# A change to a kernel

A Trainium2 kernel in raw Bass. Each change is traced through the code before it is run; then its result is given, and at the end why.

## The inputs

From the reference program:

~~~python
D_MODEL = 2048
BATCH = 1
SEQ = 256
DEPTH = 1
MIX_WIDTH = D_MODEL
ATTN_WIDTH = MIX_WIDTH // 2
LRU_WIDTH = MIX_WIDTH - ATTN_WIDTH
HEAD_DIM = 64
N_Q_HEADS = ATTN_WIDTH // HEAD_DIM
N_KV_HEADS = 4
Q_PER_KV = N_Q_HEADS // N_KV_HEADS
WINDOW = 128
BLOCK = 128
ROPE_THETA = 10000.0
LRU_BLOCK = 64
N_LRU_BLOCKS = LRU_WIDTH // LRU_BLOCK
CONV_WIDTH = 4
CONV_PAD_LEFT = 2
CONV_PAD_RIGHT = CONV_WIDTH - 1 - CONV_PAD_LEFT
LRU_C = 8.0
PEER_HEADS = 8
PEER_QDIM = 256
PEER_HALF = PEER_QDIM // 2
N_KEYS = 128
N_EXPERTS = N_KEYS * N_KEYS
PEER_TOPK = 16
PEER_CHUNK = 128
EPS = 1e-6
NEG = -1e30
Q_COLS = N_Q_HEADS * HEAD_DIM
KV_COLS = N_KV_HEADS * HEAD_DIM
IN_COLS = Q_COLS + 2 * KV_COLS + 2 * LRU_WIDTH
DEPTH_2 = 2
N_A_LAYERS = DEPTH_2 // 2
N_B_LAYERS = DEPTH_2 - N_A_LAYERS
SSD_EXPAND = 2
SSD_D_INNER = SSD_EXPAND * D_MODEL
SSD_HEAD_DIM = 64
SSD_N_HEADS = SSD_D_INNER // SSD_HEAD_DIM
SSD_N_GROUPS = 8
SSD_HEADS_PER_GROUP = SSD_N_HEADS // SSD_N_GROUPS
def setup_inputs(seed=0):
    out = dict(first_inputs(seed))
    for name, value in second_inputs(seed + 1).items():
        if name != "x":
            out[name + "_2"] = value
    return out
def setup_inputs(seed=0):
    import zlib
    import numpy as np
    out = dict(_drawn_inputs(seed))
    spreads = {}
    factors = {'sink': 8.0,
     'fwd_ba': 8.0,
     'fwd_bx': 8.0,
     'bwd_ba': 8.0,
     'bwd_bx': 8.0,
     'g_attn_out': 4.927,
     'g_lru_out': 5.356,
     'g_ffn': 8.0,
     'ada_b_2': 6.647,
     'ln_g_2': 3.938,
     'ln_b_2': 4.016,
     'a_conv_b_2': 8.0,
     'a_D_2': 8.0,
     'a_norm_g_2': 8.0}
    for name, (base, spread) in spreads.items():
        noise = np.random.default_rng([zlib.crc32(name.encode()), seed]).standard_normal(out[name].shape)
        drawn = base * np.exp(spread * noise) if base else spread * noise
        out[name] = __import__('jax').numpy.asarray(drawn.astype(out[name].dtype))
    for name, factor in factors.items():
        out[name] = (out[name] * factor).astype(out[name].dtype)
    return out
~~~

## The kernel

This version passes the check below. Parts that the changes do not touch are left out, as marked.

~~~python
from contextlib import ExitStack
import numpy as np
import concourse.bass as bass
from concourse import mybir
ALU = mybir.AluOpType
ACT = mybir.ActivationFunctionType
AX = mybir.AxisListType
F32 = mybir.dt.float32
F32R = mybir.dt.float32r
BF16 = mybir.dt.bfloat16
U32 = mybir.dt.uint32
ds = bass.ds
P = 128
S = 256
TT = S // P
D = 2048
KC = D // P
# ... lines 18 to 25 left out
LC = LRU // P
# ... lines 27 to 90 left out
        self.eng, self.sem, self.n = eng, sem, 0
# ... lines 92 to 98 left out
    def wait(self, back=0):
# ... lines 100 to 111 left out
def build(nc, a, out):
    ctx = ExitStack()
    with ctx:
# ... lines 115 to 119 left out
        def sem(name):
            if name not in names:
                names[name] = ctx.enter_context(nc.semaphore(name))
            return names[name]
        PS = psum("PS", [P, 8, 512])
# ... lines 125 to 136 left out
        xt_hi = sb("xt_hi", [P, KC, S], F32R)
# ... lines 138 to 143 left out
        st_hi = sb("st_hi", [P, 2, S], F32R)
# ... lines 145 to 174 left out
        wbd = sb("wbd", [P, 4, LC, P], F32, gating)
# ... lines 176 to 298 left out
        xt_turned, xt_hi_done, xt_lo_done = sem("xt_turned"), sem("xt_hi_done"), sem("xt_lo_done")
# ... lines 300 to 342 left out
        def _(sp):
# ... lines 344 to 384 left out
        def _(pool):
            pool.memset(wbd[:, :, :, :], 0.0).then_inc(sem("bd_zero"), 1)
            pool.wait_ge(sem("bd_zero"), 1)
            pool.wait_ge(lo_done, 4)
            pool.dma_start(cw[:, :], a["cw"]).then_inc(sem("window_loaded"), 16)
            pool.dma_start(sinkb[:, :], a["sink"].partition_broadcast(P)).then_inc(sem("window_loaded"), 16)
            for kind in range(4):
                for half in range(2):
                    pool.dma_start(wbd[64 * half:64 * half + 64, kind, :, 64 * half:64 * half + 64],
                                   a["gate_w"][kind, half]).then_inc(sem("bd_loaded"), 16)
            def low(body, u):
                pool.wait_ge(hi_done, 4 * body + u + 1)
                pool.tensor_tensor(w_lo[:, u, :], raw[:, u, :], w_hi[:, u, :].bitcast(F32), ALU.subtract)\
                    .then_inc(lo_done, 1)
            def lows(name, start=0, end=None):
                if start == 0:
                    pool.wait_ge(lo_done, 4 * (FIRST_BODY[name] + 1))
                with pool.Fori(start, end or NB[name]) as j:
                    for u in range(4):
                        low(j + (FIRST_BODY[name] + 1), u)
            def load_row(n):
                pool.dma_start(decay_rows[:, n % 4, :], decay_kept[n].partition_broadcast(P))\
                    .then_inc(sem(f"decay_loaded{n % 4}"), 16)
            lows("gate")
            pool.wait_ge(sem("x1_done"), 1)
            pool.dma_start(skT, a["skT"]).then_inc(sem("keys_loaded"), 16)
            lows("up0", 0, POOL_BODIES)
            def ada_tile(stage, segment, k, q, slot, buffer):
                pool.wait_ge(sem(f"ada_used{slot}"), k + (ADA_LOADS[stage, slot] + 1))
                pool.dma_start(buffer[:, slot, :], a["ada_w"][3 * k + (48 * segment + q)])\
                    .then_inc(sem(f"ada_loaded{slot}"), 16)
            def ada_tiles(stage, k, buffer):
                for q in range(3):
                    ada_tile(stage, ADA_SEGMENT[stage], k, q, q, buffer)
            for quarter in range(1, QUARTERS):
                with pool.Fori(0, 16) as k:
                    for slot, segment in enumerate((0, 5)):
                        ada_tile(f"up{quarter}", segment, k, quarter - 1, slot, ada)
                down = f"down{quarter - 1 if quarter < 3 else 3}"
                with pool.Fori(0, 16) as k:
                    ada_tiles(down, k, ada)
            pool.wait_ge(sem("peer_added"), 2 * QUARTERS)
            pool.dma_start(row[:, :], a["rows"][0].partition_broadcast(P)).then_inc(sem("rows_loaded"), 16)
            pool.dma_start(w_dt[:, :, :], a["w_dt"]).then_inc(sem("w_dt_loaded"), 16)
            pool.dma_start(causal[:, :], a["causal"]).then_inc(sem("w_dt_loaded"), 16)
            lows("xbc", 0, 14)
            pool.wait_ge(sem("decay_stored"), 16)
            for n in range(4):
                load_row(n)
            lows("xbc", 14)
            pool.wait_ge(sem("mod_done"), 6)
            ada_tiles("z", 0, ada_z)
            for n in range(4, SHEADS + 6):
                if n < SHEADS:
                    pool.wait_ge(sem("decays_read"), n - 3)
                    load_row(n)
                if n >= 6 and (n - 6) % 4 < 3 and (n - 6) // 4 < 15:
                    q = (n - 6) % 4
                    ada_tile("z", ADA_SEGMENT["z"], (n - 6) // 4 + 1, q, q, ada_z)
            pool.wait_ge(sem("sums_out"), SG)
            ada_tiles("a_out", 0, ada_a)
            pool.wait_ge(sem("gates_out"), 1)
            pool.dma_start(gates_kept.rearrange("n (c p) -> c n p", p=P), gate_t[:, :, :]).then_inc(sem("gates_stored"), 16)
            pool.wait_ge(sem("gates_stored"), 16)
            pool.dma_start(a_gate[:, :], gates_kept[0].partition_broadcast(P)).then_inc(sem("gate_loaded"), 16)
            with pool.Fori(1, 16) as k:
                ada_tiles("a_out", k, ada_a)
            pool.wait_ge(sem("ln_moments"), 1)
            for r in range(2):
                pool.dma_start(a_rows[:, r, :], a["rows"][1 + r].partition_broadcast(P)).then_inc(sem("rows_loaded"), 16)
            pool.dma_start(cd[:, :], a["cd"]).then_inc(sem("distances_loaded"), 16)
            with pool.Fori(0, 16) as k:
                ada_tiles("kv2", k, ada_k)
            pool.wait_ge(tile_used, 4 * FIRST_BODY["b_out"])
            pool.dma_start(gate_row[:, :], gates_kept[1].partition_broadcast(P)).then_inc(sem("gate_loaded"), 16)
            pool.wait_ge(sem("head_product"), DH)
            for r in range(2):
                pool.dma_start(last_rows[:, r, :], a["rows"][3 + r].partition_broadcast(P))\
                    .then_inc(sem("rows_loaded"), 16)
        @block.tensor
        def _(pe):
            def three(o, w_h, w_l, x_h, x_l, start, stop):
# ... lines 467 to 472 stand in the diff
                    pe.wait_ge(lo_done, 4 * j + (4 * FIRST_BODY[name] + u + 1))
                    for k in range(8):
                        w = slice(k * P, k * P + P)
                        last = three(o, w_hi[:, u, w], w_lo[:, u, w],
                                     source[0][:, 8 * h + k, :], source[1][:, 8 * h + k, :],
                                     h == 0 and k == 0, h == 1 and k == 7)
                    last.then_inc(tile_used, 1)
            def channel_blocks(name, free, before):
                with pe.Fori(0, NB[name]) as j:
                    for b in range(2):
                        pe.wait_ge(free, 2 * j + before + b + 1)
                        block_product(name, j, b, PS[:, b, 0:S])
            def turned_blocks(name, free, before, n, between=()):
                for h in range(2):
                    pe.wait_ge(lo_done, 4 * FIRST_BODY[name] + h + 1)
                    for k in range(8):
                        pe.wait_ge(xt_lo_done, KC * n + max(8 * h + k, 8) + 1)
                        w = slice(k * P, k * P + P)
                        last = three(PS[:, 0, 0:S], w_hi[:, h, w], w_lo[:, h, w],
                                     xt_hi[:, 8 * h + k, :], xt_lo[:, 8 * h + k, :],
                                     h == 0 and k == 0, h == 1 and k == 7)
                    last.then_inc(tile_used, 1)
                pe.wait_ge(free, before + 2)
                block_product(name, 0, 1, PS[:, 1, 0:S])
                start = 1
                for end, work in between:
                    if end > start:
                        with pe.Fori(start, end) as j:
                            for b in range(2):
                                pe.wait_ge(free, 2 * j + before + b + 1)
                                block_product(name, j, b, PS[:, b, 0:S])
                    work()
                    start = end
                with pe.Fori(start, NB[name]) as j:
                    for b in range(2):
                        pe.wait_ge(free, 2 * j + before + b + 1)
                        block_product(name, j, b, PS[:, b, 0:S])
            def step_product():
                pe.wait_ge(sem("w_dt_split"), 2)
                for k in range(KC):
                    last = three(PS[0:SHEADS, 2, 0:S], w_dt_hi[:, k, :], w_dt_lo[:, k, :], xt_hi[:, k, :], xt_lo[:, k, :],
                                 k == 0, k == KC - 1)
                last.then_inc(sem("dt_product"), 1)
            def token_columns(tiles, body0, bank0, kpt, after=None, source=(xt_hi, xt_lo)):
                n = 16 // kpt
                for i in range(n):
                    pe.wait_ge(lo_done, tiles + (body0 * 4 + i + 1))
                    for kk in range(kpt):
                        k = i * kpt + kk
                        for tt in range(TT):
                            for g in range(2 // kpt):
                                c = (kk if kpt == 2 else g) * 512
                                o = PS[:, bank0 + tt * (2 // kpt) + g, :]
                                t = slice(tt * P, tt * P + P)
                                u = i % 4
                                pe.matmul(o, source[0][:, k, t], w_hi[:, u, c:c + 512], start=k == 0, stop=False)
                                pe.matmul(o, source[1][:, k, t], w_hi[:, u, c:c + 512], start=False, stop=False)
                                last = pe.matmul(o, source[0][:, k, t], w_lo[:, u, c:c + 512],
                                                 start=False, stop=k == KC - 1)
                    last.then_inc(tile_used, 1)
                    if after:
                        after(i)
            def turn(n, by=None):
                for c in range(KC):
# ... lines 537 to 542 stand in the diff
                        o, x = PS[:, c % 8, tt * P:tt * P + P], X[:, tt, c * P:c * P + P]
                        if by:
                            last = pe.matmul(o, x, by(tt), start=True, stop=True)
# ... lines 546 to 551 stand in the diff
            pe.wait_ge(sem("diag_done"), 1)
            turn(0, lambda tt: diag[:, tt, :])
            turned_blocks("rec", dve_free, DVE_BLOCKS["rec"], 0)
            pe.wait_ge(sem("bd_loaded"), 128)
            def gate_unit(n):
                kind, pair = GATE_UNITS[n]
                pe.wait_ge(dve_free, 2 + DVE_BLOCKS["rec"] + 2 * pair + 2)
                if n >= 2:
                    pe.wait_ge(sem("unit_read"), n - 1)
                for c in range(2):
                    last = pe.matmul(PS[:, 6 + n % 2, c * S:c * S + S], wbd[:, kind, 2 * pair + c, :],
                                     convT[:, 2 * pair + c, :], start=True, stop=True)
                last.then_inc(sem("unit_done"), 1)
            def gate_units(tile):
                if tile < 8:
                    gate_unit(2 * tile)
                    gate_unit(2 * tile + 1)
            token_columns(0, FIRST_BODY["q"], 2, 1, after=gate_units)
            token_columns(0, FIRST_BODY["kv"], 0, 2)
            steps = [(tt, g) for tt in range(TT) for g in range(NKV)]
            def gate_half(s):
                b, h = divmod(s, 2)
                if h == 0 and b < 2:
                    pe.wait_ge(sem("q_out"), 2)
                elif h == 0:
                    pe.wait_ge(act_free, ACT_BLOCKS["gate"] + b + 1)
                pe.wait_ge(lo_done, 4 * FIRST_BODY["gate"] + s + 1)
                for k in range(8):
                    w = slice(k * P, k * P + P)
                    last = three(PS[:, 2 + b % 2, 0:S], w_hi[:, s % 4, w], w_lo[:, s % 4, w],
                                 xt_hi[:, 8 * h + k, :], xt_lo[:, 8 * h + k, :], h == 0 and k == 0, h == 1 and k == 7)
                last.then_inc(tile_used, 1)
            def turn_heads():
                pe.wait_ge(sem("q_out"), 2)
                pe.wait_ge(sem("unit_read"), 16)
                pe.wait_ge(sem("rope_done"), 1)
                for tt in range(TT):
                    for c in range(QC // P):
                        pe.transpose(PS[:, 4 + c // 2, (c % 2) * S + tt * P:(c % 2) * S + tt * P + P],
                                     qn[:, tt, c * P:c * P + P], ident)
                    for g in range(NKV):
                        last = pe.transpose(PS[:, g // 2, (g % 2) * S + tt * P:(g % 2) * S + tt * P + P],
                                            kdup[:, tt, g, :, :].rearrange("p a d -> p (a d)"), ident)
                last.then_inc(sem("qk_turned"), 1)
            def scores(n):
                tt, g = steps[n]
                if n:
                    pe.wait_ge(sem("scores_read"), n)
                else:
                    pe.wait_ge(sem("qkT_done"), 2)
                for i in range(2):
                    for par in range(2):
                        h = slice(64 * par, 64 * par + 64)
                        last = pe.matmul(PS[:, par, i * S:i * S + S],
                                         qT[h, 2 * g + i, tt * P:tt * P + P], kT[h, g, :], start=True, stop=True)
                last.then_inc(sem("scores_done"), 1)
            def turn_probs(n):
                pe.wait_ge(sem("probs_done"), n + 1)
                if n:
                    pe.wait_ge(sem("pT_done"), n)
                for i in range(4):
                    for kc in range(2):
                        last = pe.transpose(PS[:, 4 + i // 2, ((i % 2) * 2 + kc) * P:((i % 2) * 2 + kc + 1) * P],
                                            pr[:, i, kc * P:kc * P + P], ident)
                last.then_inc(sem("p_turned"), 1)
            def values(n):
                tt, g = steps[n]
                pe.wait_ge(sem("pT_done"), n + 1)
                if n:
                    pe.wait_ge(sem("attn_out"), n)
                for i in range(4):
                    for kc in range(2):
                        last = pe.matmul(PS[:, 6, i * HD:i * HD + HD], pT[:, 2 * i + kc, :],
                                         kvn[:, kc, NKV * HD + g * HD:NKV * HD + g * HD + HD],
                                         start=kc == 0, stop=kc == 1, skip_group_check=True)
                last.then_inc(sem("pv_done"), 1)
            for s in range(16):
                gate_half(s)
                if s == 2:
                    turn_heads()
                if s in VALUES_AT:
                    values(VALUES_AT.index(s))
                if s in TURN_AT:
# ... lines 635 to 642 stand in the diff
                pe.wait_ge(sem("lru_squared"), 1)
                for c in range(LC):
                    last = pe.matmul(PS[:, 7, 0:S], ones, rr[:, 1, c, :], start=c == 0, stop=c == LC - 1)
                last.then_inc(sem("lru_summed"), 1)
            def out_tile(t, rows=range(TT)):
                half, m = t // 16, t % 16
                pe.wait_ge(lo_done, 4 * FIRST_BODY["w_out"] + t + 1)
                if half == 0:
                    pe.wait_ge(sem("y_low"), m + 1)
                for tt in rows:
                    for g in range(2):
                        o = PS[:, 4 * half + 2 * tt + g, :]
                        t_, c = slice(tt * P, tt * P + P), slice(g * 512, g * 512 + 512)
                        pe.matmul(o, y_hi[:, m, t_], w_hi[:, t % 4, c], start=m == 0, stop=False,
                                  skip_group_check=True)
                        pe.matmul(o, y_lo[:, m, t_], w_hi[:, t % 4, c], start=False, stop=False,
                                  skip_group_check=True)
# ... lines 660 to 665 stand in the diff
                    last = pe.matmul(PS[:, 4 + c // 2, (c % 2) * S + tt * P:(c % 2) * S + tt * P + P],
                                     yn[:, tt, c * P:c * P + P], diag[:, tt, :], start=True, stop=True)
                if c % 2:
                    last.then_inc(sem("y_turned"), 1)
            pe.wait_ge(act_free, 2 + ACT_BLOCKS["gate"] + 8)
            pe.wait_ge(sem("scores_read"), 8)
            for t in range(30):
                if t == 16:
                    pe.wait_ge(sem("lru_root"), 1)
                out_tile(t).then_inc(tile_used, 1)
                if t == 4:
                    recurrent_sum()
            out_tile(30, (0,))
# ... lines 679 to 684 stand in the diff
            turned_blocks("w_pq", act_free, ACT_BLOCKS["w_pq"], 1)
            pe.wait_ge(sem("keys_loaded"), 16)
            def score_keys(tt):
                if tt == 0:
                    pe.wait_ge(act_free, 2 + ACT_BLOCKS["w_pq"] + 16)
                else:
                    pe.wait_ge(sem("scores_out"), 1)
                for i in range(2 * PH):
                    last = pe.matmul(PS[:, 4 - 2 * tt + i // 4, (i % 4) * NK:(i % 4 + 1) * NK],
                                     pqT[:, i, tt * P:tt * P + P], skT[:, i, :], start=True, stop=True)
                last.then_inc(sem("keys_scored"), 1)
            def up_body(name, j):
                for b in range(2):
                    pe.wait_ge(act_free, 2 * j + (ACT_BLOCKS[name] + b + 1))
                    block_product(name, j, b, PS[:, b, 0:S])
            for b in range(2):
                pe.wait_ge(act_free, ACT_BLOCKS["up0"] + b + 1)
                block_product("up0", 0, b, PS[:, b, 0:S])
                score_keys(b)
            with pe.Fori(1, 12) as j:
                up_body("up0", j)
            pe.wait_ge(sem("slots_done"), 1)
            pe.wait_ge(sem("scores_out"), 2)
            for what in range(3):
                for tt in range(TT):
                    last = pe.transpose(PS[:, 2 + what, tt * P:tt * P + P],
                                        slots[:, what, tt * PH:(tt + 1) * PH, :].rearrange("p h k -> p (h k)"), ident)
            last.then_inc(sem("slots_turned"), 1)
            with pe.Fori(12, 16) as j:
                up_body("up0", j)
            pe.wait_ge(sem("route_over"), 2)
            pe.sem_inc(sem("gates_spread"), 2)
            def spread_parts(n, n_before, r, bank):
                pe.wait_ge(sem("hot_done"), 2 * n + (2 * n_before + 2))
                pe.wait_ge(sem("gates_applied"), n + (n_before + 1))
                for t in range(8):
                    o = PS[:, bank + t // 4, (t % 4) * P:(t % 4) * P + 3 * EB]
                    last = pe.matmul(o, hot1[:, r, t // 2, :, t % 2], hot2_gate[:, r, :, t // 2, :, t % 2],
                                     start=True, stop=True, skip_group_check=True)
                last.then_inc(sem("gates_spread"), 1)
            def ada_sum(stage, count, acc):
                for q in range(count):
                    pe.wait_ge(sem(f"ada_used{q}"), ADA_LOADS[stage, q] + 17)
                for q in range(count):
                    for c in range(4):
                        last = pe.matmul(PS[:, 7, 4 * q + c:4 * q + c + 1], acc[:, q, c * P:c * P + P],
                                         ones[:, 0:1], start=True, stop=True, skip_group_check=True)
                last.then_inc(sem("ada_summed"), 1)
            def up_stage(quarter, n_before):
                up = f"up{quarter}"
                if quarter > 1:
                    pe.wait_ge(sem("peer_added"), 2 * quarter - 3)
                def spread_body(j, added=0):
                    for b in range(2):
                        if b and added:
                            pe.wait_ge(sem("peer_added"), added)
                        spread_parts(2 * j + b, n_before, b, 2 + 2 * b)
                        pe.wait_ge(act_free, 2 * j + (ACT_BLOCKS[up] + b + 1))
                        block_product(up, j, b, PS[:, b, 0:S])
                spread_body(0, 2 * quarter - 2)
                if quarter > 1:
                    pe.wait_ge(sem("peer_added"), 2 * quarter - 2)
                    ada_sum(f"down{quarter - 2}", 3, acc_down)
                with pe.Fori(1, 16) as j:
                    spread_body(j)
            def down_tile(name, j, u, half, start=False, stop=False, last_block=None, rows=(1, 0)):
                pe.wait_ge(lo_done, 4 * (j + FIRST_BODY[name]) + u + 1)
                pe.wait_ge(stage_lo_done, 4 * j + (CHUNKS[name] + u + 1))
                for tt in rows:
                    if tt == 0 and last_block:
                        pe.wait_ge(act_free, last_block)
                    for g in range(2):
                        o = PS[:, 4 * half + 2 * tt + g, :]
                        t, c = slice(tt * P, tt * P + P), slice(g * 512, g * 512 + 512)
                        pe.matmul(o, st(st_hi, st2_hi, u)[:, t], w_hi[:, u, c], start=start, stop=False,
                                  skip_group_check=True)
                        pe.matmul(o, st(st_lo, st2_lo, u)[:, t], w_hi[:, u, c], start=False, stop=False,
                                  skip_group_check=True)
                        last = pe.matmul(o, st(st_hi, st2_hi, u)[:, t], w_lo[:, u, c], start=False, stop=stop,
                                         skip_group_check=True)
                return last
            def down_stage(quarter, n_before, spreading, sums):
                down = f"down{quarter}"
                if quarter:
                    pe.wait_ge(sem("peer_added"), 2 * quarter - 1)
                pe.wait_ge(sem("gates_applied"), 2 + EB * (quarter + 1))
                def body(j, half, **at_end):
                    for u in range(4):
                        if spreading and u in ((0, 1) if half == 0 else (1, 3)):
                            b = u if half == 0 else u // 2
                            spread_parts(2 * j + b, n_before, b, 4 - 4 * half + 2 * b)
                        down_tile(down, j, u, half).then_inc(tile_used, 1)
                def first_body(half):
                    for u in range(4):
                        last_block = None
                        if half == 0 and u == 0 and quarter < 3:
                            last_block = 2 + ACT_BLOCKS[f"up{quarter + 1}"] + EB
                        down_tile(down, 8 * half, u, half, start=u == 0, last_block=last_block).then_inc(tile_used, 1)
                        if spreading and u in ((0, 1) if half == 0 else (1, 2)):
                            b = u - half
                            pe.wait_ge(sem("peer_added"), 2 * quarter + half)
                            spread_parts(16 * half + b, n_before, b, 4 - 4 * half + 2 * b)
                first_body(0)
                if sums:
                    if quarter:
                        pe.wait_ge(sem("peer_added"), 2 * quarter)
                    ada_sum(f"up{sums}", 2, acc_up)
                with pe.Fori(1, 7) as j:
                    body(j, 0)
                for u in range(4):
                    if spreading and u < 2:
                        spread_parts(14 + u, n_before, u, 4 + 2 * u)
                    down_tile(down, 7, u, 0, stop=u == 3).then_inc(tile_used, 1)
                if quarter:
                    pe.wait_ge(sem("peer_added"), 2 * quarter)
                if sums:
                    pe.wait_ge(sem("mod_done"), 2 * sums - 1)
                if spreading:
                    pe.wait_ge(sem("gates_applied"), 2 + n_before + 16)
                first_body(1)
                with pe.Fori(9, 15) as j:
                    body(j, 1)
                for u in range(4 if quarter < 3 else 2):
                    if spreading and u % 2 == 0:
                        spread_parts(30 + u // 2, n_before, u // 2, u)
                    down_tile(down, 15, u, 1, stop=u == 3).then_inc(tile_used, 1)
                if quarter == 3:
                    down_tile(down, 15, 2, 1, rows=(0,))
                    down_tile(down, 15, 3, 1, stop=True, rows=(0,)).then_inc(sem("first_rows"), 1)
                    down_tile(down, 15, 2, 1, rows=(1,)).then_inc(tile_used, 1)
                    down_tile(down, 15, 3, 1, stop=True, rows=(1,)).then_inc(tile_used, 1)
            up_stage(1, 0)
            down_stage(0, 0, False, 1)
            up_stage(2, EB)
            down_stage(1, 0, False, 2)
# ... lines 820 to 825 stand in the diff
                step_product()
                ada_sum("down3", 3, acc_down)
            def turn_steps():
                pe.wait_ge(sem("decay_done"), 1)
                for tt in range(TT):
                    t = slice(tt * P, tt * P + P)
                    pe.transpose(PS[:, 3, tt * 64:tt * 64 + 64], dts[:, 0, t], ident[0:SHEADS, 0:SHEADS])
                    last = pe.transpose(PS[:, 3, P + tt * 64:P + tt * 64 + 64], dts[:, 1, t], ident[0:SHEADS, 0:SHEADS])
                last.then_inc(sem("dt_turned"), 1)
            def turn_group(g):
                bank = 0 if g else 5
                if g:
                    pe.wait_ge(sem("xd_done"), 2 * g)
                    pe.wait_ge(sem("cb_done"), g)
                for tt in range(TT):
                    for c in range(4):
                        last = pe.transpose(PS[:, bank + tt, c * P:c * P + P], xbc[:, 4 * g + c, tt * P:tt * P + P], ident)
                last.then_inc(sem("xs_turned"), 1)
            def cb_group(g):
                bank = 0 if g else 4
                if g:
                    pe.wait_ge(sem("xd_done"), 2 * g + 2)
                pe.matmul(PS[:, bank, 0:S], xbc[:, g + XC, 0:P], xbc[:, g + XC + SG, :],
                          start=True, stop=True, skip_group_check=True)
                pe.matmul(PS[:, bank, S:S + P], xbc[:, g + XC, P:S], xbc[:, g + XC + SG, P:S],
                          start=True, stop=True, skip_group_check=True).then_inc(sem("cb_product"), 1)
            def group_sum(g, bank=2):
                pe.wait_ge(sem("chunks_summed"), g + 1)
                if g:
                    pe.wait_ge(sem("sums_out"), g)
                pe.matmul(PS[:, bank, 0:S], ones, sq[:, 0, :], start=True, stop=True, skip_group_check=True)\
                    .then_inc(sem("group_summed"), 1)
            def first_group():
                pe.wait_ge(sem("conv_read"), 2 + XC + SG + 1)
                turn_group(0)
                cb_group(0)
            turned_blocks("xbc", dve_free, DVE_BLOCKS["xbc"], 2,
                          ((1, step_and_modulation), (6, turn_steps), (22, first_group)))
            pe.wait_ge(sem("mod_done"), 7)
            def y_pair(b):
                g = b // 4
                pe.wait_ge(sem("mixed"), 2 * b + 2)
                if b % 4 == 0:
                    pe.wait_ge(sem("xd_done"), 2 * g + 2)
                if b >= 2:
                    pe.wait_ge(sem("y_added"), b - 1)
                heads = [(slice(64 * r, 64 * r + 64), (2 * b + r) % 8 * 64, (2 * b + r) % 4) for r in range(2)]
                for rows, k, m in heads:
                    pe.matmul(PS[rows, 5 + b % 2, 0:S], xd[:, g % 2, 0, k:k + 64], ex[:, m, 0:S], start=True, stop=False,
                              skip_group_check=True)
                for rows, k, m in heads:
                    pe.matmul(PS[rows, 5 + b % 2, P:S], xd[:, g % 2, 1, k:k + 64], ex[:, m, S:S + P],
                              start=False, stop=True, skip_group_check=True).then_inc(sem("y_product"), 1)
            for n in range(SHEADS):
                g, k = divmod(n, 8)
                h, b = n % 2, n // 2
                if h == 0 and b >= 2:
                    pe.wait_ge(sem("z_taken"), b - 1)
                pe.wait_ge(lo_done, 4 * FIRST_BODY["z"] + n + 1)
                for kk in range(8):
                    w = slice(kk * P, kk * P + P)
                    last = three(PS[:, z_bank[b % 2], 0:S], w_hi[:, n % 4, w], w_lo[:, n % 4, w],
                                 xt_hi[:, 8 * h + kk, :], xt_lo[:, 8 * h + kk, :],
                                 h == 0 and kk == 0, h == 1 and kk == 7)
                last.then_inc(tile_used, 1)
                if h:
                    y_pair(b)
                if n == 0:
                    pe.wait_ge(sem("ssd_ready"), 1)
                    pe.wait_ge(dve_free, 2 + DVE_BLOCKS["xbc"] + BC)
                if k == 0 and g + 1 < SG:
                    turn_group(g + 1)
                if k == 4 and g + 1 < SG:
                    cb_group(g + 1)
                if k == (6 if g + 1 < SG else 5) and g:
                    group_sum(g - 1)
            def norm_tile(i, rows=range(TT)):
                pe.wait_ge(lo_done, 4 * FIRST_BODY["a_out"] + i + 1)
                if i < XC:
                    pieces = [(i, g * 512, 2 * tt + g, tt) for tt in range(TT) for g in range(2)]
# ... lines 906 to 909 left out
                for chunk, c, bank, tt in pieces:
                    y_h, y_l = (st_hi, st_lo) if chunk < 2 else (a_hi, a_lo)
                    t, o = slice(tt * P, tt * P + P), PS[:, bank, :]
                    pe.matmul(o, y_h[:, chunk, t], w_hi[:, i % 4, c:c + 512], start=chunk == 0, stop=False,
                              skip_group_check=True)
                    pe.matmul(o, y_l[:, chunk, t], w_hi[:, i % 4, c:c + 512], start=False, stop=False,
                              skip_group_check=True)
                    last = pe.matmul(o, y_h[:, chunk, t], w_lo[:, i % 4, c:c + 512], start=False, stop=chunk == XC - 1,
                                     skip_group_check=True)
# ... lines 919 to 975 left out
            def head_scores(h):
# ... lines 977 to 980 left out
                for g in range(DG):
                    pe.matmul(PS[:, 2, g * P:g * P + P], q_st[:, g, 0:P], k2T[:, h + g * DH, 0:P],
                              start=True, stop=True, skip_group_check=True)
                    last = pe.matmul(PS[:, 3 + g // 2, (g % 2) * S:(g % 2) * S + S], q_st[:, g, P:S],
                                     k2T[:, h + g * DH, :], start=True, stop=True, skip_group_check=True)
# ... lines 986 to 994 left out
            def head_values(h):
# ... lines 996 to 998 left out
                for g in range(DG):
                    pe.matmul(PS[:, 7, 0:P], pT2[:, g, :], v2n[:, 0, h * P + g * 1024:h * P + g * 1024 + P],
                              start=g == 0, stop=g == DG - 1, skip_group_check=True)
                for g in range(DG):
                    for kt in range(2):
                        last = pe.matmul(PS[:, 7, P:2 * P], pT2[:, 3 + 2 * g + kt, :],
                                         v2n[:, kt, h * P + g * 1024:h * P + g * 1024 + P],
                                         start=g == 0 and kt == 0, stop=g == DG - 1 and kt == 1,
                                         skip_group_check=True)
# ... lines 1008 to 1025 left out
            def out_tile(i):
# ... lines 1027 to 1029 left out
                for k in range(2):
                    chunk = 2 * pair + k
                    for tt in range(TT):
                        o, t, c = PS[:, 2 * part + tt, :], slice(tt * P, tt * P + P), slice(k * 512, k * 512 + 512)
                        pe.matmul(o, o_hi[:, chunk, t], w_hi[:, i % 4, c], start=chunk == 0, stop=False,
                                  skip_group_check=True)
                        pe.matmul(o, o_lo[:, chunk, t], w_hi[:, i % 4, c], start=False, stop=False,
                                  skip_group_check=True)
                        last = pe.matmul(o, o_hi[:, chunk, t], w_lo[:, i % 4, c], start=False, stop=chunk == DH - 1,
                                         skip_group_check=True)
# ... lines 1040 to 1052 left out
        def _(act):
# ... lines 1054 to 1067 left out
            def turned(n, scale, bias=None, ahead=None):
                for c in range(KC):
# ... lines 1070 to 1072 left out
                    act.activation(xt_hi[:, c, :], PS[:, c % 8, 0:S], ACT.Identity, scale=scale(c),
                                   bias=bias(c) if bias else 0.0).then_inc(xt_hi_done, 1)
            def balanced(n, scale, bias, ahead=None):
                for c in range(KC):
# ... lines 1077 to 1084 left out
                    act.activation(xt_hi[:, c, :], PS[:, c % 8, 0:S], ACT.Identity, scale=scale[:, c:c + 1],
# ... lines 1086 to 1216 left out
            def half_squares(tt, half, before=0):
                act.wait_ge(sem("x_half"), before + 2 * half + tt + 1)
# ... lines 1219 to 1264 left out
            def stage_hid(quarter, chunk, u):
                act.activation(st(st_hi, st2_hi, u), one(hid[quarter % 2], chunk), ACT.Copy)\
# ... lines 1267 to 1369 left out
            for n in range(SHEADS):
# ... lines 1371 to 1385 left out
                if n == 61:
                    act.wait_ge(sem("ssd_normed"), 2)
                    for s in range(2):
                        act.activation(st_hi[:, s, :], xbc[:, s, :], ACT.Copy).then_inc(stage_hi_done, 1)
# ... lines 1390 to 1419 left out
            def values_out(g):
# ... lines 1421 to 1423 left out
                bank = 2 * (g % 2)
                act.activation(v2n[:, :, g * 512:(g + 1) * 512], PS[:, bank:bank + 2, :], ACT.Copy)\
# ... lines 1426 to 1489 left out
        def _(dve):
# ... lines 1491 to 1508 left out
            def turned(n, scale, bias=None, ahead=None):
                if not bias:
                    for c in range(KC):
# ... lines 1512 to 1514 left out
                        dve.scalar_tensor_tensor(xt_lo[:, c, :], PS[:, c % 8, 0:S], scale(c),
                                                 xt_hi[:, c, :].bitcast(F32), ALU.mult, ALU.subtract)\
# ... lines 1517 to 1525 left out
                for c in range(KC):
# ... lines 1527 to 1529 left out
                    dve.tensor_tensor(xt_lo[:, c, :], xtmp[:, c % 2, :], xt_hi[:, c, :].bitcast(F32), ALU.subtract)\
                        .then_inc(xt_lo_done, 1)
            def balanced(n, scale, bias, ahead=None):
                for c in range(KC):
# ... lines 1534 to 1544 left out
                    dve.tensor_tensor(xt_lo[:, c, :], xtmp[:, c % 2, :], xt_hi[:, c, :].bitcast(F32), ALU.subtract)\
# ... lines 1546 to 1698 left out
            def add_columns(tt, half):
                x = X[:, tt, half * TILE:half * TILE + TILE]
                dve.tensor_tensor(x, x, banks(4 * half + 2 * tt, 2), ALU.add).then_inc(sem("x_half"), 1)
# ... lines 1702 to 1722 left out
            dve.wait_ge(sem("x_half"), 4)
# ... lines 1724 to 1813 left out
            def apply_parts(n, n_before, quarter, b, bank):
                dve.wait_ge(sem("gates_spread"), n + (n_before + 3))
                x = hid[quarter % 2][:, :, ds(8 * n, 8)]
                parts = PS[:, bank:bank + 2, :].rearrange("p k n -> p (k n)")\
# ... lines 1818 to 1864 left out
            def stage_hid(quarter, chunk, seq, u):
                dve.wait_ge(stage_hi_done, seq + (CHUNKS[f"down{quarter}"] + 1))
                dve.tensor_tensor(st(st_lo, st2_lo, u), one(hid[quarter % 2], chunk), st(st_hi, st2_hi, u).bitcast(F32),
                                  ALU.subtract).then_inc(stage_lo_done, 1)
            def add_half(quarter, half):
# ... lines 1870 to 1872 left out
                if quarter == 3:
                    for tt in range(TT):
                        add_columns(tt, half)
                    dve.wait_ge(sem("x_half"), 2 * half + 6)
# ... lines 1877 to 1882 left out
            def down_stage(quarter, n_before=0, spreading=False, sums=None, products=True, next_spread=None, more=False):
# ... lines 1884 to 1937 left out
                dve.wait_ge(sem("x_half"), 8)
# ... lines 1939 to 2056 left out
            def inverted_sum(g, bank=2):
                dve.wait_ge(sem("group_summed"), g + 1)
                o = rg[:, S * g:S * g + S]
                dve.tensor_scalar(o, PS[:, bank, 0:S], 1.0 / 512, LN_EPS, ALU.mult, ALU.add).then_inc(sem("sums_out"), 1)
# ... lines 2061 to 2068 left out
            def chunk_low(c):
                dve.wait_ge(stage_hi_done, CHUNKS["a_out"] + c + 1)
                dve.wait_ge(sem("ssd_normed"), c + 1)
                if c < 2:
                    o, y_h = st_lo[:, c, :], st_hi[:, c, :]
# ... lines 2074 to 2115 left out
            A_PARTS = ((0, 1024, 0, 2), (1024, 512, 4, 1), (1536, 512, 6, 1))
            def part_product(part, tt):
                first, n, bank, step = A_PARTS[part]
# ... lines 2119 to 2123 left out
                link(dve.tensor_tensor(a_product[:, tt, 0:n], banks(bank + step * tt, step), a_gate[:, first:first + n], ALU.mult))
            def part_added(part, tt):
                first, n, bank, step = A_PARTS[part]
                x = X[:, tt, first:first + n]
                link(dve.scalar_tensor_tensor(x, x, ALPHA, a_product[:, tt, 0:n], ALU.mult, ALU.add))
            def part_moments(part, tt):
                first, n, bank, step = A_PARTS[part]
# ... lines 2131 to 2139 left out
            for i in range(4 * NB["a_out"]):
# ... lines 2141 to 2153 left out
                for _ in range(products_at[i]):
# ... lines 2155 to 2444 left out
~~~

## The check

Each version is built for the chip and then run in the instruction-level simulator with its race detector on. The run must end, and the outputs must be finite and agree with the reference within bounds. A version can fail by a data race, a semaphore race, a deadlock, NaN or inf, wrong values, a read of memory that it has not written, or a refusal by the build. The simulator fills memory that was never written with NaN and refuses most reads of bytes that still belong to an earlier tile. The race detector takes semaphore waits and drains, with what follows from them, as order. Queue order serves between TensorE's matmuls and transposes, except in the row-tile case below; on another engine it does not order a compute instruction's write after an earlier compute instruction's read, whatever the distance. It also counts as data races, when nothing orders them, two engines on one PSUM bank and 32-partition quadrant, reads included; two matmuls from different row tiles of one tiling mode into one bank and quadrant; and two Pool instructions in which different Q7 cores both read or both write the same 16 partitions, the cores being counted from each operand's start partition. A wait on an engine's compute instruction covers its earlier compute instructions. Most reads of SBUF or PSUM bytes last written under another tensor's name are refused, padding included.

## Change 1, to the kernel above

~~~diff
--- before.py
+++ after.py
@@ -467,6 +467,10 @@
                 pe.matmul(o, w_h, x_h, start=start, stop=False, skip_group_check=True)
                 pe.matmul(o, w_h, x_l, start=False, stop=False, skip_group_check=True)
                 return pe.matmul(o, w_l, x_h, start=False, stop=stop, skip_group_check=True)
+            def spare_products(n, bank):
+                for _ in range(n):
+                    pe.matmul(PS[:, bank, 0:S], xt_hi[:, 0, 0:P], xt_hi[:, 0, :], start=True, stop=True,
+                              skip_group_check=True)
             def block_product(name, j, b, o, source=(xt_hi, xt_lo)):
                 for h in range(2):
                     u = 2 * b + h
@@ -537,6 +541,7 @@
                     if c >= 8:
                         pe.wait_ge(xt_lo_done, KC * n + c - 7)
                     if n == 3 and c % 4 == 0:
+                        spare_products(8 if c else 28, c % 8)
                         pe.wait_ge(sem("x_normed"), c // 4 + 1)
                         pe.wait_ge(sem("x_normed_too"), c // 4 + 1)
                     for tt in range(TT):
@@ -546,6 +551,10 @@
                         else:
                             last = pe.transpose(o, x, ident)
                     last.then_inc(xt_turned, 1)
+            pe.wait_ge(sem("bd_zero"), 1)
+            for _ in range(9):
+                pe.matmul(PS[:, 7, 0:S], wbd[:, 0, 0, :], wbd[:, 0, 0:2, :].rearrange("p a b -> p (a b)"),
+                          start=True, stop=True, skip_group_check=True)
             pe.wait_ge(consts_loaded, 16)
             for tt in range(TT):
                 pe.wait_ge(x_loaded[tt], 16)
@@ -635,8 +644,10 @@
                     turn_probs(TURN_AT.index(s))
                 if s in SCORES_AT:
                     scores(SCORES_AT.index(s))
+            spare_products(16, 7)
             values(6)
             turn_probs(7)
+            spare_products(8, 7)
             values(7)
             def recurrent_sum():
                 pe.wait_ge(sem("y_low"), LC)
@@ -660,6 +671,7 @@
                         last = pe.matmul(o, y_hi[:, m, t_], w_lo[:, t % 4, c], start=False, stop=m == 15,
                                          skip_group_check=True)
                 return last
+            spare_products(22, 7)
             pe.wait_ge(sem("diag_done"), 2)
             for c in range(LC):
                 for tt in range(TT):
@@ -679,6 +691,8 @@
             out_tile(31, (0,)).then_inc(sem("first_rows"), 1)
             out_tile(30, (1,)).then_inc(tile_used, 1)
             out_tile(31, (1,)).then_inc(tile_used, 1)
+            pe.wait_ge(sem("x_half"), 3)
+            spare_products(28, 4)
             pe.wait_ge(sem("x1_done"), 1)
             pe.wait_ge(sem("diag_done"), 3)
             turn(1, lambda tt: diag[:, tt, :])
@@ -820,6 +834,8 @@
             up_stage(3, 2 * EB)
             down_stage(2, 3 * EB, True, None)
             down_stage(3, 0, False, 3)
+            pe.wait_ge(sem("x_half"), 7)
+            spare_products(28, 4)
             pe.wait_ge(sem("diag_done"), 4)
             turn(2, lambda tt: diag[:, tt, :])
             def step_and_modulation():
~~~

### Trace

1. The hunks in diff order.
 - `spare_products(n, bank)`: a helper. Each product writes `PS[:, bank, 0:S]` and reads `xt_hi[:, 0, 0:P]` and `xt_hi[:, 0, :]`.
 - In `turn`, for `n == 3` and `c` = 0, 4, 8, 12: 28, 8, 8, 8 spare products into bank `c % 8` = 0, 4, 0, 4, before the `x_normed` waits.
 - At the start of PE: a wait on `bd_zero`, then nine products from `wbd[:, 0, 0:2, :]` into bank 7.
 - Around `values(6)`/`turn_probs(7)`: 16 and 8 spares into bank 7.
 - Before `diag_done` 2: 22 spares into bank 7.
 - After the `w_out` tiles: a wait for `x_half` 3, 28 spares into bank 4.
 - After `down_stage(3, ...)`: a wait for `x_half` 7, 28 spares into bank 4.

2. Operand legality of the helper. `xt_hi` is F32R in SBUF, with a stationary of 128 by 128 and a moving operand of 256 columns. The output is 256 fp32 = 1 KiB, within one 2 KiB bank, as the Trainium skill's PSUM page asks. Both inputs have the same type, and `three` already mixes such F32R operands. The warm-up uses F32 `wbd` on both sides, two adjacent 128-column blocks flattened to 256, which is contiguous. Each product has `start=True`, so it leaves only its own result.

3. Start of PE. Is `wbd` written before it is read? `pool.memset(wbd[:, :, :, :], 0.0).then_inc(sem("bd_zero"), 1)` precedes `pe.wait_ge(sem("bd_zero"), 1)`, so the first read sees zeros. Bank 7 is next written by PE itself, at `c == 7` of `turn(0)`, in queue order on TensorE.

4. Does a later writer of `wbd` wait for these nine reads? Pool issues `pool.dma_start(wbd[64 * half:64 * half + 64, kind, :, ...])` after `pool.wait_ge(lo_done, 4)`. For `kind` 0 and both halves it overwrites bytes that the nine products read. The four first `lo_done` increments come from lines left out. PE's printed lines attach no increment to the nine products, and the next PE increment is `xt_turned` at the end of `c == 0`. Only if the first four low parts follow some `xt_turned` wait would the DMA be ordered behind the reads. That is open, a possible race.

5. Bank 7 in the gate phase. Its earlier use is `PS[:, 6 + n % 2, ...]` of `gate_unit`, read by others up to `unit_read` 16. `turn_heads` at `s == 2` has `pe.wait_ge(sem("unit_read"), 16)`, which precedes the spares after the loop of 16. `values` uses bank 6 and `turn_probs` banks 4 and 5. `recurrent_sum` writes bank 7 later, at `t == 4`, in PE order. The 22 spares before `diag_done` 2 come before that too. The operand `xt_hi[:, 0]` still holds turn 0, and no `turn(1)` has begun. No conflict in the printed lines.

6. Spares after `x_half` 3. `add_columns(tt, half)` reads `banks(4 * half + 2 * tt, 2)`; `half_squares` waits `before + 2 * half + tt + 1`, so half 0 gives counts 1 and 2, and half 1 with `tt` 0 gives 3. Count 3 therefore means banks 4 and 5 have been read. DVE's remaining read is banks 6 and 7. Bank 4 is free. The read of `xt_hi[:, 0]` precedes the first `xt_turned` increment of `turn(1)`, which ACT needs before it rewrites chunk 0. This one closes.

7. Spares after `x_half` 7. For quarter 3, `add_half` runs `add_columns` with `tt` 0 and 1 for half 0 and then waits `2 * half + 6`: 5 and 6; the two `add_columns` of half 1 give 7 and 8. Count 7 is again banks 4 and 5. The reads of `xt_hi` precede every increment of `turn(2)`. This closes the same way.

8. `turn(3)`, `c == 0`: 28 products to bank 0 before `x_normed`. Bank 0 held part 0 of `a_out`, read by DVE through `part_product(0, 0)` (banks 0 and 1). The call site of `turn(3)` is left out, so whether a PE wait covers that read is not visible. The `lo_done` waits of the last `norm_tile`s may cover it. For `xt_hi`, chunk 0 still has turn 2's data and no rewrite has been released.

9. `turn(3)`, `c == 4`: by then PE has done `last.then_inc(xt_turned, 1)` for `c` = 0, 1, 2, 3, bringing the count to 3*16 + 4 = 52. ACT's loop writes `xt_hi[:, c, :]` from `PS[:, c % 8, 0:S]`, chunk 0 first; its data exists at count 49. PE now issues `spare_products(8, 4)`, which reads `xt_hi[:, 0, 0:P]` and `xt_hi[:, 0, :]`. Is there a wait between? The wait `if c >= 8: pe.wait_ge(xt_lo_done, KC * n + c - 7)` does not apply at `c == 4`. The `x_normed` 2 and `x_normed_too` 2 waits stand after the spares. The previous PE waits were those for count 1, passed before chunk 0 was turned, so they cannot imply that ACT has written it.

10. Could ACT hold its write of chunk 0 until after the spares? It would have to wait for `xt_turned` 53 or more, the first count that follows them. ACT's wait lines are left out, but both `turned` and `balanced` work chunk by chunk, and the PE side frees bank `c % 8` chunk by chunk (`c - 7`). Even if ACT first finishes all its own normalisation of `X`, that work does not depend on these eight products. So PE's read and ACT's write of `xt_hi[:, 0, :]` are unordered.

11. `c == 8` and `c == 12`: `xt_lo_done` 49 and 53 are awaited first. The low part of chunk 0 subtracts `xt_hi[:, 0, :]`, so its increment follows ACT's write, and bank 0 or 4 has been read. These two close.

12. Weighing. The outputs of the spares are all overwritten, so values are not the danger. Bank 7 and the `x_half` placements hold. The strongest fault is the `c == 4` read of `xt_hi` chunk 0 beside ACT's rewrite for turn 3; the `wbd` reads against the later gate-weight DMAs are a second candidate and would come earlier in the run. Both are of one kind: the forecast is that the race detector reports unordered accesses to SBUF.

Verdict before the run: it fails with a data race (chance of passing: 12 in 100).

### Result

The version failed with a data race.

~~~text
RaceCondition: Single-core race (core 0)
WRITE(xt_hi) without proper synchronization with prior op READ(xt_hi) which is PE instruction #17927, but this WRITE is only synchronized with PE instructions through #17913.
Prior Instruction I-10795 :  PE Matmult out=[dt.float32@PS_set+2048:[[4096, 128], [1, 256]]] in=[dt.float32r@xt_hi_set:[[4096, 128], [1, 256]], dt.float32r@xt_hi_set:[[4096, 128], [1, 128]]] start_tensor_calc=True stop_tensor_calc=True tile_size=(128, 128) tile_position=(0, 0) 
Current Instruction I-16704 : ACT Activation wait:S[xt_turned]>=49 out=[dt.float32r@xt_hi_set:[[4096, 128], [1, 256]]] in=[dt.float32@PS_set:[[4096, 128], [1, 256]], dt.float32@pc_set+64:[[607, 128], [1, 1]], dt.float32@pc_set+48:[[607, 128], [1, 1]], 0] func=ActivationFunctionType.Identity  update:S[xt_hi_done]++1
~~~

## Trying a fix

Step 9 found it: PE #17927 is the last of the eight bank 4 spares (offset 2048), 14 past #17913: six transposes and eight spares. ACT waits only for `xt_turned` 49. The helper needs an input released later; chunk 15 waits for 64, likely, by ACT's chunk-by-chunk pattern.

~~~diff
--- before.py
+++ after.py
@@ -470,5 +470,5 @@
             def spare_products(n, bank):
                 for _ in range(n):
-                    pe.matmul(PS[:, bank, 0:S], xt_hi[:, 0, 0:P], xt_hi[:, 0, :], start=True, stop=True,
+                    pe.matmul(PS[:, bank, 0:S], xt_hi[:, KC - 1, 0:P], xt_hi[:, KC - 1, :], start=True, stop=True,
                               skip_group_check=True)
             def block_product(name, j, b, o, source=(xt_hi, xt_lo)):
~~~

Every spare in `turn(3)` precedes the increment to 64 that releases chunk 15, and before that the chunk holds turn 2's data, already awaited by PE. The calls outside `turn` likewise read it before the next turn's last increment. No count or space changes. The `c == 8` and `c == 12` bank writes keep their `xt_lo_done` waits. The remaining risk is a left-out rewrite of chunk 15 or a bank conflict hidden behind this stop. Chance of passing: 88 in 100.

The patched version read memory that it had not written, or went out of bounds.

~~~text
RuntimeError: Attempt to read data for sbuf tensor xt_hi (id: 13) accessed memory that's potentially conflicting with
  - a_hi (line 118, 
~~~

### A second try, on top of the first

The race diagnosis stands, but the first patch fell short. The simulator now refuses a read of `xt_hi` because the bytes conflict with `a_hi`; the message is cut after "line 118". The likely reading is that `a_hi`, the gated product that `norm_tile` multiplies between `turn(2)` and `turn(3)`, shares storage with part of `xt_hi`. It has likely overwritten chunk 15, while the first run had got past the 28 reads of chunk 0 at `c == 0`. So at `c == 4` chunk 0 is being rewritten and other chunks may belong to `a_hi`. A repair can take an operand that is live and unwritten at every call. `ident` is that: the transposes of `turn(3)` read it beside these spares, and `turn_heads` used it before. Waiting for chunk 0 at `c == 4` would also order the read, but would hold the spares behind ACT.

~~~diff
--- before.py
+++ after.py
@@ -470,5 +470,5 @@
             def spare_products(n, bank):
                 for _ in range(n):
-                    pe.matmul(PS[:, bank, 0:S], xt_hi[:, KC - 1, 0:P], xt_hi[:, KC - 1, :], start=True, stop=True,
+                    pe.matmul(PS[:, bank, 0:P], ident, ident, start=True, stop=True,
                               skip_group_check=True)
             def block_product(name, j, b, o, source=(xt_hi, xt_lo)):
~~~

No spare product touches `xt_hi` or its shared bytes any more, so both messages lose their read. All calls come after `consts_loaded` and between printed uses of `ident`, which no printed line rewrites. The output narrows to 128 columns in the same banks. What remains is a bank conflict at `c == 8` or `c == 12`, where the `xt_lo_done` waits protect the transposes and the spares alike, or a left-out later fault. Chance of passing: 88 in 100.

The patched version passed the check.

The pass confirms that, with `ident` as operand, neither of the two reads of `xt_hi` that the messages concern remains; it was not run on a chip. The patch cures the fault for the check, adds no wait and keeps each spare product, but halves the outputs to 128 columns and gives up the F32R operand `xt_hi` for `ident`, whose type is not printed. In try 1, "the chunk holds turn 2's data" did not hold up: its run was refused. Which chunks `a_hi` covers, when it is written, and that `consts_loaded` covers `ident` were guesses at left-out lines. So was try 2's claim that the transposes of `turn(3)` read `ident`, and with it that all calls stand between printed uses of it: the call of `turn(3)` is left out, and `turn` uses `ident` only when it is given no `by`.

## Why change 1 failed

Two rules decide the runs. By the check's own rules, another engine's write must be ordered after an earlier read by a wait or what follows from one. Before the change PE read no `xt_hi` inside `turn`; its products take `X` and either `by(tt)` or `ident`, so ACT's write of `xt_hi` needed no order against their reads there.

The second fault came with the first patch: most reads of bytes last written under another tensor's name are refused. A chunk that is released last is therefore no safe operand if its storage has been lent out in the meantime. No printed line rewrites `ident`, and the run that passed shows that it satisfies both rules at every call.

The Trainium skill's architecture page calls unsynchronised access a real hazard, but here only a scrap product can go wrong, and the turning products overwrite it in its bank before it is used. By the code, output values are unharmed; no chip run was made.

On a chip. Only the checker objects to this; by the code and the pages no harm to the result on a chip follows (not run).

The trace in hindsight. Step 9 decided it, and step 10 made it firm. The counts of step 9, 49 and 52, hold, as do 53 in step 10 and 49 and 53 in step 11.

Step 5 is false in "Its earlier use is `PS[:, 6 + n % 2, ...]` of `gate_unit`": `turn_heads` later writes `PS[:, 4 + c // 2, ...]`, which reaches bank 7 at `c` = 6 and 7 (1024 query columns, eight chunks). What closes that is most likely `pe.wait_ge(sem("qkT_done"), 2)` in `scores(0)`, whose increments stand in left-out lines.

Step 4's `wbd` doubt and step 8's bank 0 doubt rested on left-out lines. The patched version keeps the nine `wbd` reads and the 28 writes to bank 0, now 128 columns wide, so its pass settles both for the simulator only.

To carry over. When filler matmuls are put inside a loop that another engine follows chunk by chunk, check their operands as well as their output bank: find the first semaphore count that lets the other engine rewrite the operand, and see whether the filler comes after it. A filler that does is still in order if it follows a wait on that rewrite, as at `c` = 8 and 12. Check too that the operand's bytes still belong to it; a constant that is loaded before the filler and not rewritten is a safe choice.
